# A change to a kernel

A Trainium2 kernel in raw Bass. Each change is traced through the code before it is run; then its result is given, and at the end why.

## The inputs

From the reference program:

~~~python
D_MODEL = 1024
BATCH = 1
SEQ = 256
DEPTH = 2
GRID_W = 64
CTX_LEN = 256
NA_HEADS = 8
NA_HEAD_DIM = 64
NA_WIDTH = NA_HEADS * NA_HEAD_DIM
NA_KR_MAX = 8
NA_KC = 16
SC_WIDTH = D_MODEL - NA_WIDTH
SC_CONV_W = 3
IN_WIDTH = 3 * NA_WIDTH + 3 * SC_WIDTH
CONF_CONV_W = 31
N_EXPERTS = 16
N_GROUPS = 4
EXPERTS_PER_GROUP = N_EXPERTS // N_GROUPS
TOP_K = 2
EXPERT_FF = 512
N_EVEN = (DEPTH + 1) // 2
N_ODD = DEPTH // 2
EPS = 1e-6
kernel_name = "hybrid_natten_shortconv_conformer_grouped_moe_dit"
SPLITS = [NA_WIDTH, 2 * NA_WIDTH, 3 * NA_WIDTH, 3 * NA_WIDTH + SC_WIDTH, 3 * NA_WIDTH + 2 * SC_WIDTH]
_drawn_inputs = setup_inputs
def setup_inputs(seed: int = 0) -> dict:
    key = jax.random.key(seed)
    ks = iter(jax.random.split(key, 32))
    nrm = lambda shape, s: jax.random.normal(next(ks), shape, jnp.float32) * s
    d = D_MODEL
    return {
        "x": nrm((BATCH, SEQ, d), 1.0),
        "c": nrm((BATCH, d), 1.0),
        "ctx": nrm((BATCH, CTX_LEN, d), 1.0),
        "c_ctx": nrm((d,), 1.0),
        "norm1_g": 1.0 + nrm((DEPTH, d), 0.02),
        "norm2_g": 1.0 + nrm((DEPTH, d), 0.02),
        "w_mod": nrm((DEPTH, d, 6 * d), 0.5 * d ** -0.5),
        "b_mod": nrm((DEPTH, 6 * d), 0.02),
        "na_w_in": nrm((N_EVEN, d, IN_WIDTH), d ** -0.5),
        "na_rpb": nrm((N_EVEN, NA_HEADS, 2 * NA_KR_MAX - 1, 2 * NA_KC - 1), 0.02),
        "sc_conv_w": nrm((N_EVEN, SC_CONV_W, SC_WIDTH), SC_CONV_W ** -0.5),
        "ab_w_out": nrm((N_EVEN, d, d), d ** -0.5),
        "cf_pw1_w": nrm((N_ODD, d, 2 * d), d ** -0.5),
        "cf_pw1_b": nrm((N_ODD, 2 * d), 0.02),
        "cf_dw_w": nrm((N_ODD, CONF_CONV_W, d), CONF_CONV_W ** -0.5),
        "cf_dw_b": nrm((N_ODD, d), 0.02),
        "cf_ln_g": 1.0 + nrm((N_ODD, d), 0.02),
        "cf_ln_b": nrm((N_ODD, d), 0.02),
        "cf_pw2_w": nrm((N_ODD, d, d), d ** -0.5),
        "cf_pw2_b": nrm((N_ODD, d), 0.02),
        "router_w": nrm((d, N_EXPERTS), d ** -0.5),
        "router_b": nrm((N_EXPERTS,), 0.01),
        "moe_w1": nrm((DEPTH, N_EXPERTS, d, EXPERT_FF), d ** -0.5),
        "moe_w3": nrm((DEPTH, N_EXPERTS, d, EXPERT_FF), d ** -0.5),
        "moe_w2": nrm((DEPTH, N_EXPERTS, EXPERT_FF, d), EXPERT_FF ** -0.5),
        "final_g": 1.0 + nrm((d,), 0.02),
    }
def setup_inputs(seed=0):
    import zlib
    import numpy as np
    out = dict(_drawn_inputs(seed))
    spreads = {}
    factors = {'na_rpb': 64.0,
     'cf_pw1_b': 5.407,
     'cf_ln_g': 16.992,
     'cf_ln_b': 7.218,
     'cf_pw2_b': 13.894,
     'final_g': 8.093}
    for name, (base, spread) in spreads.items():
        noise = np.random.default_rng([zlib.crc32(name.encode()), seed]).standard_normal(out[name].shape)
        drawn = base * np.exp(spread * noise) if base else spread * noise
        out[name] = __import__('jax').numpy.asarray(drawn.astype(out[name].dtype))
    for name, factor in factors.items():
        out[name] = (out[name] * factor).astype(out[name].dtype)
    return out
~~~

## The kernel

This version passes the check below. Parts that the changes do not touch are left out, as marked.

~~~python
from contextlib import ExitStack
import concourse.bass as bass
from concourse import mybir
F32 = mybir.dt.float32
F32R = mybir.dt.float32r
I32 = mybir.dt.int32
ALU = mybir.AluOpType
ACT = mybir.ActivationFunctionType
AX = mybir.AxisListType
P = 128
D = 1024
KC = D // P
SEQ = 256
CTX = 256
NT = SEQ // P
# ... lines 16 to 26 left out
EXPERTS = 16
GROUPS = 4
PER_GROUP = EXPERTS // GROUPS
FF = 512
FC = FF // P
TILES = GROUPS + 1
# ... lines 33 to 39 left out
W_GROUP = PER_GROUP * W_EXPERT
MOD_BLOCK = 768
MODS = 12
C_ID, C_TRI, C_ROW, C_SLOT, C_MASK, C_PRIO = 0, P, 2 * P, 2 * P + TILES * P, 2 * P + TILES * P + TILES, 0
C_PRIO = C_MASK + GRID_W
C_FLIP = C_PRIO + GROUPS
C_LOW = C_FLIP + P
C_OFF = C_LOW + PER_GROUP ** 2
C_N = C_OFF + PER_GROUP ** 2
R_C, R_CC, R_CONV, R_PW1, R_DWB, R_LNG, R_LNB = 0, 8, 16, 28, 44, 52, 60
R_N = 68
PE_TAPS = 13
BA, BB, BY, BT, BX = (0, 2), (1, 3), 4, 6, 7
def expert_order():
    out = []
    for e in range(PER_GROUP):
        out += [(e, "w1"), (e, "w3")]
        if e:
            out.append((e - 1, "w2"))
    return out + [(PER_GROUP - 1, "w2")]
def first_stream():
    out = []
# ... lines 62 to 66 left out
    def between(name_cols, mods_, per):
# ... lines 68 to 71 left out
        units = out[first:]
# ... lines 73 to 98 left out
FIRST = first_stream()
# ... lines 100 to 105 left out
SECOND_W = W_FIRST + GROUPS * W_GROUP
# ... lines 107 to 134 left out
    def __init__(self, L, g, sems, spill=None, spill_raw=None):
        self.L, self.g, self.sems, self.spill, self.spill_raw = L, g, sems, spill, spill_raw
# ... lines 137 to 144 left out
    def sem(self, name):
        return (self.sems if self.spill is None else self.spill)[name]
# ... lines 147 to 157 left out
def program(nc, x, c, ctx, c_ctx, norm1_g, norm2_g, w_mod, b_mod, na_w_in, na_rpb, sc_conv_w, ab_w_out,
            cf_pw1_w, cf_pw1_b, cf_dw_w, cf_dw_b, cf_ln_g, cf_ln_b, cf_pw2_w, cf_pw2_b, router_w, router_b,
            moe_w1, moe_w3, moe_w2, final_g, consts, bias_scratch, out):
    with ExitStack() as stack:
        def sb(name, shape, dt=F32):
            return stack.enter_context(nc.sbuf_tensor(name, shape, dt))
        def sem(name):
            return stack.enter_context(nc.semaphore(name))
# ... lines 166 to 168 left out
        xres = sb("xres", [P, NT, D])
        mods_at = nc.sbuf_base
        mods = sb("mods", [P, 6 * D])
        g2keep = sb("g2keep", [P, D])
        acc = sb("acc", [P, 2, UNIT])
        gB = sb("gB", [P, D])
        cst = sb("cst", [P, C_N])
        ones = sb("ones", [P, P])
# ... lines 177 to 179 left out
        rw = sb("rw", [P, KC, EXPERTS])
        rb = sb("rb", [P, EXPERTS])
# ... lines 182 to 187 left out
        def at(name, shape, kb, dt=F32, base=None):
            n = 4
            for s in shape[1:]:
                n *= s
            where = (arena if base is None else base) + int(kb * 1024)
            assert base is not None or int(kb * 1024) + n <= room, (name, kb, room)
            return nc.alloc_sbuf_tensor_at(name, shape, dt, offset=where)
# ... lines 195 to 210 left out
        cvT = at("cvT", [P, 4, SEQ], 60.25)
        catHi = at("catHi", [P, KC, SEQ], 64.5, F32R)
        catLo = at("catLo", [P, KC, SEQ], 0, F32R, base=mods_at)
        prob = at("prob", [P, 2, 512], 8)
        bias = at("bias", [P, 2, NT, SEQ], 12)
        probT = at("probT", [P, 2, 4, P], 24)
# ... lines 217 to 225 stand in the diff
        hid = at("hid", [P, FF], 28)
        hidThi = at("hidThi", [P, FC, P], 30, F32R)
        hidTlo = at("hidTlo", [P, FC, P], 32, F32R)
# ... lines 229 to 243 stand in the diff
        fTlo = at("fTlo", [P, KC, SEQ], 8, F32R)
        uT = at("uT", [P, KC, SEQ + 2 * PAD], 16)
        sq = at("sq", [P, KC, SEQ], 16)
        cT = at("cT", [P, KC, SEQ], 25)
        sg = at("sg", [P, 2, SEQ], 33)
        mB = at("mB", [P, SEQ], 35)
# ... lines 250 to 257 left out
        ps = stack.enter_context(nc.psum_tensor("ps", [P, 8, HALF], F32))
# ... lines 259 to 273 left out
        mod_copied = sem("mod_copied")
        mod_diag_set = sem("mod_diag_set")
        ones_set = sem("ones_set")
# ... lines 277 to 304 left out
        prob_T = sem("prob_T")
        probT_set = sem("probT_set")
        attended = sem("attended")
        a_rounded = sem("a_rounded")
        a_rest = sem("a_rest")
        x_mixed = sem("x_mixed")
# ... lines 311 to 316 stand in the diff
        y_clear = sem("y_clear")
        gathered = sem("gathered")
        layer_out = sem("layer_out")
        xg_rounded = sem("xg_rounded")
        xg_rest = sem("xg_rest")
        silu_set = sem("silu_set")
# ... lines 323 to 343 left out
        spill = [{n: sem(f"spill{L}_{n}") for n in SPILL_SEMS} for L in range(2)]
# ... lines 345 to 366 left out
        def _(eng):
# ... lines 368 to 370 left out
            def load_dense(stream, u0):
                for i, unit in enumerate(stream):
                    u = u0 + i
                    free(u)
                    if unit[0] == "mod":
                        _, v, k = unit
# ... lines 377 to 379 left out
                    else:
                        _, name, c0, h = unit
# ... lines 382 to 415 left out
            eng.dma_start(xres[:], x[0].rearrange("(t p) d -> p t d", p=P)).then_inc(x_in, 16)
# ... lines 417 to 427 left out
        def _(eng):
            nc.gpsimd.memset(ones[:], 1.0).then_inc(ones_set, 1)
# ... lines 430 to 457 left out
            for h in range(HEADS):
# ... lines 459 to 472 left out
                nc.gpsimd.tensor_tensor(full, full, mask, ALU.add).then_inc(bias_masked, 1)
# ... lines 474 to 489 left out
        def _(eng):
            A = nc.scalar
            def round_dense(u, n):
# ... lines 493 to 495 left out
                A.copy(whi[:, n % SPL, :], raw[:, u % RAW, :]).then_inc(w_rounded, 1)
            def round_turn(tn, pos, j):
                tn.loaded(eng, pos)
                tn.wait(eng, "w_used", j - SPL + 1)
                A.copy(whi[:, (MOE_W[tn.L] + j) % SPL, :], raw[:, (MOE_U[tn.L] + pos) % RAW, :]).then_inc(tn.sem("w_rounded"), 1)
            def copy_mod(b):
                for i in range(2):
                    eng.wait_ge(mod_spread, 2 * b + i + 1)
                    A.copy(mods[:, b * D + i * HALF:b * D + (i + 1) * HALF], ps[:, 6 + i, :]).then_inc(mod_copied, 1)
            def copy_cols(b):
                eng.wait_ge(mod_spread, spread_count(b))
                A.copy(mcols[:, (b - 6) * KC:(b - 5) * KC], ps[:, 6 + b % 2, 0:KC]).then_inc(mod_copied, 1)
            def norm(n, srcs, dsts):
                for i, (s, d) in enumerate(zip(srcs, dsts)):
                    A.activation(d, s, ACT.Square, accum_out=stat[:, 0, i:i + 1]).then_inc(squares, 1)
                eng.wait_ge(meansq, n)
                A.activation(stat[:, 2, 0:len(srcs)], stat[:, 1, 0:len(srcs)], ACT.Sqrt).then_inc(root, 1)
            units = [(u, unit) for u, unit in enumerate(FIRST)]
# ... lines 514 to 521 left out
            eng.dma_start(cst[:], consts).then_inc(consts_in, 16)
# ... lines 523 to 531 left out
            eng.dma_start(rw[:], router_w.rearrange("(k p) n -> p k n", p=P)).then_inc(small_in, 16)
            eng.dma_start(rb[:], router_b.partition_broadcast(P)).then_inc(small_in, 16)
            eng.wait_ge(rows_T, 1)
            A.activation(cols[:, 0:16], ps[:, 6, 0:16], ACT.Silu).then_inc(cols_set, 1)
            A.copy(cols[:, 16:R_N], ps[:, 6, 16:R_N]).then_inc(cols_set, 1)
            eng.wait_ge(rows_T, 2)
            A.copy(dwT[:].rearrange("p k t -> p (k t)"), ps[:, 7, 0:KC * TAPS]).then_inc(cols_set, 1)
            eng.wait_ge(cols_set, 3)
            eng.wait_ge(ones_set, 1)
            for k in range(KC):
                A.activation(ccB[:, k, :], ones[:], ACT.Copy, scale=cols[:, R_CC + k:R_CC + k + 1]).then_inc(cc_set, 1)
# ... lines 543 to 555 left out
            for n in range(4):
                tile_done(eng, n)
                A.copy(kT[:, n, :], ps[:, n % 4, :]).then_inc(proj_taken, 1)
                if n % 2 == 1:
                    round_upto(6 + n + 1)
            for n in range(8):
                blk, tile = n // 4, n % 4
                tile_done(eng, 4 + n)
                A.copy(vv[:, tile, blk * BLOCK:(blk + 1) * BLOCK], ps[:, n % 4, 0:BLOCK]).then_inc(proj_taken, 1)
# ... lines 565 to 575 left out
            for n in range(4):
                tile_done(eng, 16 + n)
                A.copy(gcT[:, n, :], ps[:, n % 4, 0:SEQ]).then_inc(proj_taken, 1)
# ... lines 579 to 582 left out
            for n in range(4):
                eng.wait_ge(b_set, n + 1)
                A.copy(catHi[:, 4 + n, :], gated[:, n % 2, :]).then_inc(b_rounded, 1)
            for n in range(16 + 1):
# ... lines 587 to 598 left out
                if n == 14:
                    copy_cols(7)
                if n >= 1:
# ... lines 602 to 605 left out
                    A.copy(probT[:, m % 2], ps[:, m % 2, :].rearrange("p (k n) -> p k n", k=4)).then_inc(probT_set, 1)
                    if m % 4 == 3:
                        hp = m // 4
                        eng.wait_ge(attended, m + 1)
                        A.copy(catHi[:, hp, :], ps[:, 2 + hp % 2, 0:SEQ]).then_inc(a_rounded, 1)
            round_upto(len(dense_units))
            copy_cols(8)
# ... lines 613 to 646 stand in the diff
                    A.activation(silu[:, e % 2, :], ps[:, BA[e % 2], :], ACT.Silu).then_inc(tn.sem("silu_set"), 1)
                def hidT_round(tn, e):
                    tn.wait(eng, "hid_T", e + 1)
                    A.copy(hidThi[:], ps[:, BT, :].rearrange("p (k n) -> p k n", k=4)).then_inc(tn.sem("hidT_rounded"), 1)
                def y_round(tn):
                    tn.wait(eng, "y_scaled", 1)
                    A.copy(yhi[:], yg[:]).then_inc(tn.sem("y_rounded"), 1)
                def mod_piece(g, s, i):
                    eng.wait_ge(mod_spread, g * 4 + (SPREADS + 2 * s + i + 1))
                    w = MOD_BLOCK // 2
                    A.copy(mods[:, bass.ds(2 * MOD_BLOCK * g + (MOD_BLOCK * s + i * w), w)], ps[:, BX, 0:w]).then_inc(mod_copied, 1)
# ... lines 658 to 673 left out
                with eng.Fori(0, GROUPS) as g:
                    turn(Turn(L, g, sems))
                    eng.wait_ge(gathered, g + (5 * L + 2))
                    for a in range(2):
                        A.copy(xghi[:, 4 * a:4 * a + 4, :], ps[:, a, :].rearrange("p (k n) -> p k n", k=4)).then_inc(xg_rounded, 1)
# ... lines 679 to 695 left out
            def round_second(k):
                while second and second[0][2] - SECOND_W < k:
                    _, u, n = second.pop(0)
# ... lines 699 to 730 left out
            for ch in range(KC):
# ... lines 732 to 736 left out
                A.copy(sThi[:, ch, :], sT[:, ch, :]).then_inc(s_rounded, 1)
# ... lines 738 to 742 left out
        def _(eng):
            V = nc.vector
            own = [0]
            def link(ins):
                own[0] += 1
                ins.then_inc(vec, 1)
                eng.wait_ge(vec, own[0])
            def rest_dense(u, n):
                eng.wait_ge(w_rounded, n + 1)
                V.tensor_tensor(wlo[:, n % SPL, :], raw[:, u % RAW, :], whi[:, n % SPL, :], ALU.subtract).then_inc(unit_done, 1)
            def sum_mod(u, b, k, ctx_too):
# ... lines 754 to 760 left out
                V.scalar_tensor_tensor(out=acc[:, b % 2, :], in0=raw[:, u % RAW, :], scalar=cols[:, R_C + k:R_C + k + 1],
                                       in1=acc[:, b % 2, :], op0=ALU.mult, op1=ALU.add).then_inc(unit_done, 1)
# ... lines 763 to 772 left out
            def units(count):
                for _ in range(count):
                    if todo:
                        u, unit = todo.pop(0)
                        if unit[0] == "w":
                            rest_dense(u, nw[0])
                            nw[0] += 1
                        else:
                            sum_mod(u, unit[1], unit[2], False)
            def mean_eps(n, count):
                eng.wait_ge(squares, n)
                V.tensor_scalar(stat[:, 1, 0:count], stat[:, 0, 0:count], 1.0 / D, EPS, ALU.mult, ALU.add).then_inc(meansq, 1)
# ... lines 785 to 787 left out
            def fold_gain(scale, n):
                eng.wait_ge(gb_in, 16 * n)
                V.scalar_tensor_tensor(out=scale, in0=scale, scalar=1.0, in1=gB[:], op0=ALU.add, op1=ALU.mult).then_inc(g_folded, 1)
                eng.wait_ge(g_folded, n)
            def modulated(dst, src, i, gain, shift):
                link(V.scalar_tensor_tensor(out=dst, in0=src, scalar=stat[:, 0, i:i + 1], in1=gain, op0=ALU.mult, op1=ALU.mult))
                V.tensor_tensor(dst, dst, shift, ALU.add).then_inc(h_set, 1)
# ... lines 795 to 807 left out
            eng.wait_ge(mod_copied, 4)
# ... lines 809 to 812 left out
            for i in range(4):
                for a in range(2):
# ... lines 815 to 818 left out
                    V.tensor_tensor(lo, ps[:, n, :].rearrange("p (k n) -> p k n", k=4), hi, ALU.subtract).then_inc(hT_rest, 1)
# ... lines 820 to 822 left out
            for n in range(4):
# ... lines 824 to 827 left out
                V.tensor_tensor(ghp[:, n, 1:SEQ + 1], ps[:, n % 4, 0:SEQ], gcT[:, n, :], ALU.mult).then_inc(proj_vec, 1)
# ... lines 829 to 839 left out
            for n in range(4):
# ... lines 841 to 843 left out
                V.tensor_tensor(gated[:, n % 2, :], ps[:, n % 4, 0:SEQ], cvT[:, n, :], ALU.mult).then_inc(b_set, 1)
                eng.wait_ge(b_rounded, n + 1)
                V.tensor_tensor(catLo[:, 4 + n, :], gated[:, n % 2, :], catHi[:, 4 + n, :], ALU.subtract).then_inc(proj_vec, 1)
            for n in range(16 + 1):
                if n < 16:
                    h, t = n // 2, n % 2
                    eng.wait_ge(scores, n + 1)
                    V.tensor_reduce(smx[:, 0, n % 2:n % 2 + 1], ps[:, 4 + n % 2, :], AX.X, ALU.max, negate=True).then_inc(biased, 1)
                if n >= 1:
# ... lines 853 to 855 left out
                    V.tensor_scalar(prob[:, m % 2, :], prob[:, m % 2, :], smx[:, 2, m % 2:m % 2 + 1], None, ALU.mult).then_inc(normed, 1)
                    if m % 4 == 3 and m >= 4:
                        hp = m // 4 - 1
                        eng.wait_ge(a_rounded, hp + 1)
                        V.tensor_tensor(catLo[:, hp, :], ps[:, 2 + hp % 2, 0:SEQ], catHi[:, hp, :], ALU.subtract).then_inc(a_rest, 1)
# ... lines 861 to 865 left out
            V.tensor_tensor(catLo[:, 3, :], ps[:, 3, 0:SEQ], catHi[:, 3, :], ALU.subtract).then_inc(a_rest, 1)
            def mix(n, base, gate, tmp, extra=None):
# ... lines 868 to 871 left out
                if extra is not None:
                    link(V.tensor_tensor(tmp[:, n % 2, :], src, extra[:, cols_], ALU.add))
                    src = tmp[:, n % 2, :]
                link(V.tensor_tensor(tmp[:, n % 2, :], src, gate[:, cols_], ALU.mult))
                V.tensor_tensor(xres[:, t, cols_], xres[:, t, cols_], tmp[:, n % 2, :], ALU.add).then_inc(x_mixed, 1)
            g1 = mods[:, 2 * D:3 * D]
            for n in range(8):
                if n == 2:
                    upto(32)
                mix(n, PROJ["out"], g1, ytmp)
# ... lines 882 to 891 stand in the diff
                    units(8)
                (SCO, SEL, PAIR, GRP, EQ, W4, ONE, RANK, T1, GSEL, GATE, POS, RR, T2) = range(14)
                def r(i, n=EXPERTS):
                    return rt[:, i, :, 0:n]
                def grp(i):
# ... lines 897 to 905 stand in the diff
                s_j = sel.unsqueeze(2).broadcast_to(full)
                q0, q1 = pairs[:, 0], pairs[:, 1]
                wide = [P, NT * GROUPS, PER_GROUP ** 2]
                off = cst[:, C_OFF:C_OFF + PER_GROUP ** 2].unsqueeze(1).broadcast_to(wide)
                low = cst[:, C_LOW:C_LOW + PER_GROUP ** 2].unsqueeze(1).broadcast_to(wide)
                groups = rt[:, GRP, :, 0:GROUPS]
                link(V.tensor_tensor(by_pair(q0), s_i, s_j, ALU.add))
                V.tensor_tensor(by_pair(q1), s_j, s_i, ALU.is_ge).then_inc(vec, 1)
                own[0] += 1
                link(V.tensor_tensor(q0, q0, off, ALU.add))
                V.tensor_reduce(rt[:, RANK].rearrange("p t n -> p (t n)")[:, 0:NT * GROUPS], q0, AX.X, ALU.max).then_inc(vec, 1)
                own[0] += 1
                link(V.tensor_tensor(q1, q1, low, ALU.mult))
                link(V.tensor_tensor(by_pair(q0), s_j, s_i, ALU.is_gt))
                gsc = rt[:, RANK].rearrange("p t n -> p (t n)")[:, 0:NT * GROUPS].rearrange("p (t g) -> p t g", t=NT)
                link(V.tensor_reduce(r(EQ, 1), gsc, AX.X, ALU.max))
                link(V.tensor_tensor(r(W4, GROUPS), gsc, r(EQ, 1).broadcast_to([P, NT, GROUPS]), ALU.is_equal))
                prio = cst[:, C_PRIO:C_PRIO + GROUPS].unsqueeze(1).broadcast_to([P, NT, GROUPS])
                V.tensor_tensor(q0, q0, q1, ALU.max).then_inc(vec, 1)
                own[0] += 1
                link(V.tensor_tensor(r(W4, GROUPS), r(W4, GROUPS), prio, ALU.mult))
                link(V.tensor_reduce(r(EQ, 1), r(W4, GROUPS), AX.X, ALU.max))
# ... lines 928 to 947 stand in the diff
                link(V.tensor_tensor(r(T1, GROUPS), r(ONE, GROUPS), prio, ALU.mult))
                link(V.tensor_reduce(r(T2, 1), r(T1, GROUPS), AX.X, ALU.add))
                link(V.tensor_scalar(r(T2, 1), r(T2, 1), -float(P), float(P * GROUPS), ALU.mult, ALU.add))
                link(V.tensor_scalar(r(W4, 1), r(POS, 1), P - 0.5, None, ALU.is_gt))
                link(V.tensor_scalar(r(T1, 1), r(T2, 1), -1.0, float(P * GROUPS - P), ALU.mult, ALU.add))
                link(V.tensor_tensor(r(T1, 1), r(T1, 1), r(W4, 1), ALU.mult))
# ... lines 954 to 959 stand in the diff
                link(V.tensor_tensor(rt[:, RR, 0, 4:8], rt[:, RR, 0, 0:GROUPS], cst[:, C_PRIO:C_PRIO + GROUPS], ALU.mult))
                link(V.tensor_reduce(rt[:, RR, 1, 1:2], rt[:, RR, 0, 4:8], AX.X, ALU.add))
# ... lines 962 to 982 stand in the diff
                    V.tensor_tensor(wlo[:, n % SPL, :], raw[:, (MOE_U[L] + pos) % RAW, :], whi[:, n % SPL, :],
                                    ALU.subtract).then_inc(tn.sem("unit_done"), 1)
                def mod_diag(g, s):
                    if s == 0:
                        eng.wait_ge(mod_copied, SPREADS)
                    eng.wait_ge(mod_spread, g * 4 + (SPREADS - 4 + 2 * (s + 1)))
                    n = MOD_BLOCK // P
                    V.tensor_tensor(acc[:, s, 0:MOD_BLOCK].rearrange("p (k n) -> p k n", k=n),
                                    ident.unsqueeze(1).broadcast_to([P, n, P]),
                                    mcols[:, bass.ds(g * 2 * n + s * n, n)].unsqueeze(2).broadcast_to([P, n, P]),
                                    ALU.mult).then_inc(mod_diag_set, 1)
                def y_scale(tn):
                    tn.wait(eng, "w_used", 0 if tn.spill is None else W_GROUP)
                    V.tensor_tensor(yg[:].rearrange("p (a n) -> p a n", a=2), ps[:, BY:BY + 2, :],
                                    g2keep[:].rearrange("p (a n) -> p a n", a=2), ALU.mult).then_inc(tn.sem("y_scaled"), 1)
                def y_remainder(tn):
                    tn.wait(eng, "y_rounded", 1)
                    V.tensor_tensor(ylo[:], yg[:], yhi[:], ALU.subtract).then_inc(tn.sem("y_rest"), 1)
                def x_add(tn, i):
# ... lines 1002 to 1004 left out
                    V.tensor_tensor(dst, dst, ps[:, XBANK[i], :], ALU.add).then_inc(tn.sem("x_added"), 1)
                def set_spread(column):
                    return V.tensor_scalar(spread[:], posB[:], column, None, ALU.is_equal)
                def hid_mul(tn, e):
# ... lines 1009 to 1014 left out
                    V.scalar_tensor_tensor(out=hid[:], in0=silu[:, e % 2, :], scalar=gate, in1=ps[:, BB[e % 2], :],
                                           op0=ALU.mult, op1=ALU.mult).then_inc(tn.sem("hid_set"), 1)
# ... lines 1017 to 1020 left out
                def turn(tn):
                    looped = tn.spill is None
                    for pos, (kind, j) in enumerate(tn.stream()):
# ... lines 1024 to 1035 left out
                        if looped:
# ... lines 1037 to 1039 left out
                            if j == SCATTER[3] + 6:
                                set_spread(cst[:, bass.ds(tn.g + C_SLOT, 1)]).then_inc(vec, 1)
                        rest_turn(tn, pos, j)
                    hidT_remainder(tn, PER_GROUP - 1)
                eng.wait_ge(g2_kept, L + 1)
                with eng.Fori(0, GROUPS) as g:
                    turn(Turn(L, g, sems))
                    for a in range(2):
                        eng.wait_ge(xg_rounded, g * 2 + (10 * L + 3 + a))
                        V.tensor_tensor(xglo[:, 4 * a:4 * a + 4, :], ps[:, a, :].rearrange("p (k n) -> p k n", k=4),
                                        xghi[:, 4 * a:4 * a + 4, :], ALU.subtract).then_inc(xg_rest, 1)
# ... lines 1051 to 1058 left out
                with eng.If(over > 0):
                    tn = spill_turn(L)
                    set_spread(cst[:, C_SLOT + GROUPS:C_SLOT + GROUPS + 1]).then_inc(spread_set, 1)
# ... lines 1062 to 1075 left out
            eng.wait_ge(mod_copied, SPREADS + 4 * GROUPS)
# ... lines 1077 to 1085 left out
            for t in range(NT):
                for a in range(2):
# ... lines 1088 to 1091 left out
                    V.tensor_tensor(lo, ps[:, 2 * t + a, :].rearrange("p (k n) -> p k n", k=4), hi, ALU.subtract).then_inc(hT_rest, 1)
            link(V.memset(uT[:, :, 0:PAD], 0.0))
            link(V.memset(uT[:, :, PAD + SEQ:], 0.0))
            def conv(c0, until):
                first = own[0]
                for i, tap in enumerate(range(PE_TAPS, TAPS)):
                    for m in range(2):
                        ch = c0 + m
                        src, w = uT[:, ch, tap:tap + SEQ], dwT[:, ch, tap:tap + 1]
                        if i:
                            eng.wait_ge(vec, first + 2 * i + m - 1)
# ... lines 1103 to 1107 left out
                        ins.then_inc(vec, 1)
# ... lines 1109 to 1112 left out
                for m in range(2):
                    ch = c0 + m
                    eng.wait_ge(vec, own[0] - 1 + m)
                    eng.wait_ge(diag_used, PE_TAPS * (ch + 1))
                    V.tensor_tensor(cT[:, ch, :], cT[:, ch, :], ps[:, ch, 0:SEQ], ALU.add).then_inc(conv_set, 1)
            for j in range(4):
                for m in range(2):
                    ch = 2 * j + m
                    eng.wait_ge(proj_taken, 20 + ch + 1)
                    V.scalar_tensor_tensor(out=uT[:, ch, PAD:PAD + SEQ], in0=ps[:, ch, 0:SEQ],
                                           scalar=cols[:, R_PW1 + ch:R_PW1 + ch + 1], in1=sg[:, ch % 2, :],
                                           op0=ALU.add, op1=ALU.mult).then_inc(gate_set, 1)
# ... lines 1125 to 1129 left out
            V.tensor_tensor(cT[:], cT[:], mB[:].unsqueeze(1).broadcast_to([P, KC, SEQ]), ALU.subtract).then_inc(centred, 1)
            eng.wait_ge(centred, 1)
            eng.wait_ge(ln_sum, 2)
            V.tensor_scalar(mB[:], ps[:, BX, 0:SEQ], 1.0 / D, EPS, ALU.mult, ALU.add).then_inc(centred, 1)
            eng.wait_ge(root, 4)
            link(V.reciprocal(mB[:], rB[:]))
            for q in range(4):
                V.tensor_tensor(cT[:, 2 * q:2 * q + 2, :], cT[:, 2 * q:2 * q + 2, :],
                                mB[:].unsqueeze(1).broadcast_to([P, 2, SEQ]), ALU.mult).then_inc(centred, 1)
            for ch in range(KC):
                eng.wait_ge(s_rounded, ch + 1)
                V.tensor_tensor(sTlo[:, ch, :], sT[:, ch, :], sThi[:, ch, :], ALU.subtract).then_inc(s_rest, 1)
# ... lines 1142 to 1154 left out
        def _(eng):
# ... lines 1156 to 1160 left out
            def spread_mod(b):
# ... lines 1162 to 1167 left out
                for i in range(2):
                    T.matmul(ps[:, 6 + i, :], ones[:], acc[:, b % 2, i * HALF:(i + 1) * HALF], start=True, stop=True).then_inc(mod_spread, 1)
            def spread_cols(b):
                eng.wait_ge(mod_copied, 12 if b < 8 else spread_count(b - 2))
                last_u = max(u for u, unit in enumerate(FIRST) if unit[0] == "mod" and unit[1] == b)
                eng.wait_ge(unit_done, last_u + 1)
                for k in range(KC):
                    ins = T.matmul(ps[:, 6 + b % 2, k:k + 1], acc[:, b % 2, k * P:(k + 1) * P], ones[:, 0:1],
                                   start=True, stop=True)
                ins.then_inc(mod_spread, 1)
            eng.wait_ge(consts_in, 16)
            eng.wait_ge(rows_in, 16 * 9)
            T.transpose(ps[:, 6, 0:R_N], stage[:], cst[0:R_N, C_ID:C_ID + R_N]).then_inc(rows_T, 1)
# ... lines 1181 to 1200 left out
            eng.wait_ge(mod_copied, 4)
# ... lines 1202 to 1309 left out
            for n in range(16):
# ... lines 1311 to 1319 left out
                if n == 6:
                    spread_cols(6)
                if n == 12:
                    spread_cols(7)
                eng.wait_ge(probT_set, n + 1)
                hp, lo = h // 2, (h % 2) * DH
                if n % 4 == 0 and hp >= 2:
                    eng.wait_ge(a_rest, hp - 1)
                for q in range(4):
                    ins = T.matmul(ps[lo:lo + DH, 2 + hp % 2, t * P:(t + 1) * P], vv[:, q, h * DH:(h + 1) * DH],
# ... lines 1330 to 1344 stand in the diff
                    eng.wait_ge(h_set, 4 + 4 * L + t + 1)
                    for a in range(2):
                        for k in range(4):
                            ins = T.transpose(ps[:, 2 * t + a, k * P:(k + 1) * P],
                                              htok[:, t, (4 * a + k) * P:(4 * a + k + 1) * P], ident)
                        ins.then_inc(h_T, 1)
# ... lines 1351 to 1362 stand in the diff
                T.matmul(ps[:, BX, 68:72], tri, one(1), start=True, stop=False)
# ... lines 1364 to 1392 stand in the diff
                    if i == 0:
                        tn.wait(eng, "y_rest", 1)
                        if L == 0 and tn.spill is None:
                            eng.wait_ge(mod_copied, tn.g * 4 + SPREADS)
                    elif XBANK[i] == XBANK[i - 1]:
                        tn.wait(eng, "x_added", i)
# ... lines 1399 to 1402 left out
                def transpose_hidden(tn, e):
                    tn.wait(eng, "hid_set", e + 1)
                    for k in range(FC):
                        ins = T.transpose(ps[:, BT, k * P:(k + 1) * P], hid[:, k * P:(k + 1) * P], ident)
                    ins.then_inc(tn.sem("hid_T"), 1)
                def mod_piece(tn, s, i):
# ... lines 1409 to 1413 left out
                    if not (s == 0 and i == 0):
                        eng.wait_ge(mod_copied, g * 4 + (SPREADS + 2 * s + i))
                    w = MOD_BLOCK // 2
                    T.matmul(ps[:, BX, 0:w], ones[:], acc[:, s, i * w:(i + 1) * w], start=True, stop=True).then_inc(mod_spread, 1)
# ... lines 1418 to 1547 left out
def spread_count(b):
    return 2 * (b + 1) if b < 6 else 12 + b - 5
SPREADS = spread_count(MODS - 1)
PROJ = {"out": 28, "pw1": 36, "pw2": 36 + 16}
def tile_ends():
    out, tiles, units = [], 0, 0
    for per, blocks in ((2, 2), (4, 2), (2, 2), (2, 2), (2, 2), (2, 2), (2, 4), (2, 8), (2, 4)):
        for _ in range(blocks):
            if units == W_FIRST:
                units = SECOND_W
# ... lines 1558 to 1601 left out
~~~

## The check

Each version is built for the chip and then run in the instruction-level simulator with its race detector on. The run must end, and the outputs must be finite and agree with the reference within bounds. A version can fail by a data race, a semaphore race, a deadlock, NaN or inf, wrong values, a read of memory that it has not written, or a refusal by the build. The simulator fills memory that was never written with NaN and refuses most reads of bytes that still belong to an earlier tile. The race detector takes semaphore waits and drains, with what follows from them, as order. Queue order serves between TensorE's matmuls and transposes, except in the row-tile case below; on another engine it does not order a compute instruction's write after an earlier compute instruction's read, whatever the distance. It also counts as data races, when nothing orders them, two engines on one PSUM bank and 32-partition quadrant, reads included; two matmuls from different row tiles of one tiling mode into one bank and quadrant; and two Pool instructions in which different Q7 cores both read or both write the same 16 partitions, the cores being counted from each operand's start partition. A wait on an engine's compute instruction covers its earlier compute instructions. Most reads of SBUF or PSUM bytes last written under another tensor's name are refused, padding included.

## Change 1, to the kernel above

~~~diff
--- before.py
+++ after.py
@@ -217,9 +217,7 @@
         gated = at("gated", [P, 2, SEQ], 28)
         smx = at("smx", [P, 3, 2], 30)
         ytmp = at("ytmp", [P, 2, BLOCK], 30.5)
-        hhi = at("hhi", [P, NT, D], 0, F32R)
-        hlo = at("hlo", [P, NT, D], 8, F32R)
-        htok = at("htok", [P, NT, D], 16)
+        htok = at("htok", [P, NT, D], 0)
         xghi = at("xghi", [P, KC, P], 16, F32R)
         xglo = at("xglo", [P, KC, P], 20, F32R)
         silu = at("silu", [P, 2, FF], 24)
@@ -229,15 +227,14 @@
         yg = at("yg", [P, D], 34)
         yhi = at("yhi", [P, D], 38, F32R)
         ylo = at("ylo", [P, D], 42, F32R)
-        pick = at("pick", [P, NT, TILES * P], 46, F32R)
+        pick = at("pick", [P, NT, TILES * P], 46)
         spread = at("spread", [P, SEQ], 51, F32R)
         posB = at("posB", [P, SEQ], 52)
         gslot = at("gslot", [P, TILES, EXPERTS], 53)
         gspill = at("gspill", [P, PER_GROUP], 53.5)
         diag = at("diag", [P, NT, P], 54)
         rt = at("rt", [P, 14, NT, EXPERTS], 55)
-        gatehi = at("gatehi", [P, NT, EXPERTS], 57, F32R)
-        gatelo = at("gatelo", [P, NT, EXPERTS], 57.25, F32R)
+        scoT = at("scoT", [EXPERTS, SEQ], 58.5)
         pairs = at("pairs", [P, 2, NT * GROUPS, PER_GROUP ** 2], 57.5)
         hTr = at("hTr", [P, KC, SEQ], 60)
         fThi = at("fThi", [P, KC, SEQ], 0, F32R)
@@ -311,6 +308,7 @@
         g2_kept = sem("g2_kept")
         vec = sem("vec")
         routed = sem("routed")
+        pick_set = sem("pick_set")
         route_pe = sem("route_pe")
         route_act = sem("route_act")
         flag_set = sem("flag_set")
@@ -613,34 +611,28 @@
             copy_cols(9)
             def experts(L):
                 eng.wait_ge(x_mixed, (L + 1) * 8)
+                norm(2 + 2 * L, [xres[:, 0], xres[:, 1]], [htok[:, 0], htok[:, 1]])
                 if L == 0:
                     eng.wait_ge(mod_copied, 12)
-                    A.copy(g2keep[:], mods[:, 5 * D:6 * D]).then_inc(g2_kept, 1)
-                else:
-                    A.copy(g2keep[:], mods[:, 5 * D:6 * D]).then_inc(g2_kept, 1)
-                norm(2 + 2 * L, [xres[:, 0], xres[:, 1]], [htok[:, 0], htok[:, 1]])
+                A.copy(g2keep[:], mods[:, 5 * D:6 * D]).then_inc(g2_kept, 1)
                 for t in range(NT):
                     for a in range(2):
                         n = 8 + 8 * L + 2 * t + a
                         eng.wait_ge(h_T, n + 1)
                         A.copy(hTr[:, 4 * a:4 * a + 4, t * P:(t + 1) * P],
                                ps[:, 2 * t + a, :].rearrange("p (k n) -> p k n", k=4)).then_inc(hT_rounded, 1)
-                eng.wait_ge(route_pe, 4 * L + 1)
-                A.activation(rt[:, 0].rearrange("p t n -> p (t n)"), ps[:, BX, 0:NT * EXPERTS], ACT.Sigmoid) \
-                 .then_inc(route_act, 1)
-                for t in range(NT):
-                    A.copy(hhi[:, t, :], htok[:, t, :]).then_inc(route_act, 1)
-                eng.wait_ge(routed, 3 * L + 2)
-                A.copy(gatehi[:], rt[:, 10]).then_inc(route_act, 1)
-                eng.wait_ge(route_pe, 4 * L + 3)
-                A.copy(posB[:], ps[:, BT, 0:SEQ]).then_inc(route_act, 1)
-                eng.wait_ge(route_pe, 4 * L + 4)
-                A.copy(gslot[:].rearrange("p t n -> p (t n)"), ps[:, BX, 0:TILES * EXPERTS]).then_inc(route_act, 1)
+                eng.wait_ge(route_pe, 5 * L + 1)
+                A.activation(scoT[:], ps[0:EXPERTS, BX, P:P + SEQ], ACT.Sigmoid).then_inc(route_act, 1)
+                if L == 0:
+                    copy_cols(10)
                 eng.wait_ge(gathered, 5 * L + 1)
                 for a in range(2):
                     A.copy(xghi[:, 4 * a:4 * a + 4, :], ps[:, a, :].rearrange("p (k n) -> p k n", k=4)).then_inc(xg_rounded, 1)
+                eng.wait_ge(route_pe, 5 * L + 4)
+                A.copy(posB[:], ps[:, BT, 0:SEQ]).then_inc(route_act, 1)
+                eng.wait_ge(route_pe, 5 * L + 5)
+                A.copy(gslot[:].rearrange("p t n -> p (t n)"), ps[:, BX, 0:TILES * EXPERTS]).then_inc(route_act, 1)
                 if L == 0:
-                    copy_cols(10)
                     copy_cols(11)
                 def silu_of(tn, e):
                     tn.wait(eng, "w_used", W13[e] + 4)
@@ -882,10 +874,12 @@
                 if n >= 2:
                     units(2)
             def experts(L):
+                fold_gain(mods[:, 4 * D:5 * D], [2, 4][L])
+                if L == 0:
+                    units(3)
                 mean_eps([6, 10][L], 2)
                 inv_root([2, 5][L], 2)
                 eng.wait_ge(x_mixed, 8 * (L + 1))
-                fold_gain(mods[:, 4 * D:5 * D], [2, 4][L])
                 for t in range(NT):
                     modulated(htok[:, t, :], xres[:, t, :], t, mods[:, 4 * D:5 * D], mods[:, 3 * D:4 * D])
                 if L == 0:
@@ -897,9 +891,10 @@
                     return rt[:, i].rearrange("p t (g e) -> p t g e", e=PER_GROUP)
                 def by_pair(tile):
                     return tile.rearrange("p n (i j) -> p n i j", i=PER_GROUP)
-                eng.wait_ge(route_act, 6 * L + 1)
+                sco = ps[:, BX, 0:NT * EXPERTS].rearrange("p (t n) -> p t n", t=NT)
+                eng.wait_ge(route_pe, 5 * L + 2)
                 eng.wait_ge(small_in, 32)
-                link(V.tensor_tensor(r(SEL), r(SCO), rb[:].unsqueeze(1).broadcast_to([P, NT, EXPERTS]), ALU.add))
+                link(V.tensor_tensor(r(SEL), sco, rb[:].unsqueeze(1).broadcast_to([P, NT, EXPERTS]), ALU.add))
                 sel = rt[:, SEL].rearrange("p t (g e) -> p (t g) e", e=PER_GROUP)
                 full = [P, NT * GROUPS, PER_GROUP, PER_GROUP]
                 s_i = sel.unsqueeze(3).broadcast_to(full)
@@ -928,20 +923,16 @@
                 link(V.tensor_tensor(r(ONE, GROUPS), r(W4, GROUPS), r(EQ, 1).broadcast_to([P, NT, GROUPS]), ALU.is_equal))
                 V.tensor_reduce(rt[:, T1].rearrange("p t (g e) -> p (t g) e", e=PER_GROUP), by_pair(q0), AX.X, ALU.add) \
                  .then_inc(routed, 1)
-                eng.wait_ge(routed, 3 * L + 1)
+                eng.wait_ge(routed, 2 * L + 1)
                 link(V.tensor_scalar(r(GSEL), r(T1), 1.5, None, ALU.is_lt))
                 one_b = rt[:, ONE, :, 0:GROUPS].unsqueeze(3).broadcast_to([P, NT, GROUPS, PER_GROUP])
                 link(V.tensor_tensor(grp(GSEL), grp(GSEL), one_b, ALU.mult))
-                link(V.tensor_tensor(r(T1), r(GSEL), r(SCO), ALU.mult))
+                link(V.tensor_tensor(r(T1), r(GSEL), sco, ALU.mult))
                 link(V.tensor_reduce(r(T2, 1), r(T1), AX.X, ALU.add))
                 link(V.reciprocal(r(EQ, 1), r(T2, 1)))
                 V.tensor_tensor(r(GATE), r(T1), r(EQ, 1).broadcast_to([P, NT, EXPERTS]), ALU.mult).then_inc(routed, 1)
-                for t in range(NT):
-                    eng.wait_ge(route_act, 6 * L + t + 2)
-                    V.tensor_tensor(hlo[:, t, :], htok[:, t, :], hhi[:, t, :], ALU.subtract).then_inc(vec, 1)
-                    own[0] += 1
-                eng.wait_ge(routed, 3 * L + 2)
-                eng.wait_ge(route_pe, 4 * L + 2)
+                eng.wait_ge(routed, 2 * L + 2)
+                eng.wait_ge(route_pe, 5 * L + 3)
                 cnt = ps[:, BX, 64:64 + 3 * GROUPS]
                 link(V.tensor_tensor(r(T1, GROUPS), cnt[:, 0:2 * GROUPS].rearrange("p (t g) -> p t g", t=NT), r(ONE, GROUPS), ALU.mult))
                 link(V.tensor_reduce(r(POS, 1), r(T1, GROUPS), AX.X, ALU.add))
@@ -954,6 +945,9 @@
                 link(V.tensor_tensor(r(T2, 1), r(T2, 1), r(T1, 1), ALU.add))
                 link(V.tensor_tensor(r(POS, 1), r(POS, 1), r(T2, 1), ALU.add))
                 for t in range(NT):
+                    V.tensor_scalar(pick[:, t, :], cst[:, C_ROW:C_ROW + TILES * P], rt[:, POS, t, 0:1], None, ALU.is_equal) \
+                     .then_inc(pick_set, 1)
+                for t in range(NT):
                     link(V.tensor_scalar(diag[:, t, :], ident, rt[:, POS, t, 0:1], None, ALU.mult))
                 link(V.tensor_scalar(rt[:, RR, 0, 0:GROUPS], cnt[:, 2 * GROUPS:3 * GROUPS], P + 0.5, None, ALU.is_gt))
                 link(V.tensor_reduce(rt[:, RR, 1, 0:1], rt[:, RR, 0, 0:GROUPS], AX.X, ALU.add))
@@ -962,21 +956,17 @@
                 link(V.tensor_scalar(rt[:, RR, 1, 2:3], rt[:, RR, 1, 0:1], float(GROUPS), None, ALU.mult))
                 link(V.tensor_tensor(rt[:, RR, 1, 1:2], rt[:, RR, 1, 2:3], rt[:, RR, 1, 1:2], ALU.subtract))
                 V.tensor_copy(flag[:], rt[:, RR, 1, 0:2]).then_inc(flag_set, 1)
-                eng.wait_ge(route_act, 6 * L + 4)
-                for t in range(NT):
-                    link(V.tensor_scalar(pick[:, t, :], cst[:, C_ROW:C_ROW + TILES * P], rt[:, POS, t, 0:1], None, ALU.is_equal))
-                V.tensor_tensor(gatelo[:], rt[:, GATE], gatehi[:], ALU.subtract).then_inc(routed, 1)
                 V.memset(spread[:].bitcast(F32), 0.0).then_inc(y_clear, 1)
                 V.memset(ps[:, BY:BY + 2, :], 0.0).then_inc(y_clear, 1)
                 if L == 0:
                     units(len(todo))
-                eng.wait_ge(route_act, 6 * L + 6)
-                link(V.tensor_reduce(gspill[:], gslot[:, GROUPS, :].rearrange("p (g e) -> p e g", e=PER_GROUP), AX.X, ALU.add))
                 eng.wait_ge(y_clear, 2 * L + 2)
                 for a in range(2):
                     eng.wait_ge(xg_rounded, 10 * L + a + 1)
                     V.tensor_tensor(xglo[:, 4 * a:4 * a + 4, :], ps[:, a, :].rearrange("p (k n) -> p k n", k=4),
                                     xghi[:, 4 * a:4 * a + 4, :], ALU.subtract).then_inc(xg_rest, 1)
+                eng.wait_ge(route_act, 3 * L + 3)
+                link(V.tensor_reduce(gspill[:], gslot[:, GROUPS, :].rearrange("p (g e) -> p e g", e=PER_GROUP), AX.X, ALU.add))
                 def rest_turn(tn, pos, j):
                     n = MOE_W[L] + j
                     tn.wait(eng, "w_rounded", j + 1)
@@ -1330,15 +1320,16 @@
                                    probT[:, n % 2, q, :], start=(q == 0), stop=(q == 3))
                 ins.then_inc(attended, 1)
             eng.wait_ge(a_rest, 4)
-            spread_cols(8)
             def after_mix(base, x0):
                 def free(n):
                     if n - base >= 4:
                         eng.wait_ge(x_mixed, x0 + n - base - 3)
                 return free
-            for _ in range(4):
+            for i in range(4):
                 block_right(lambda k, part, t: (catHi, catLo)[part][:, k, t * P:(t + 1) * P], range(NT), four,
                             after_mix(PROJ["out"], 0))
+                if i == 0:
+                    spread_cols(8)
             spread_cols(9)
             def experts(L):
                 for t in range(NT):
@@ -1351,12 +1342,15 @@
                 eng.wait_ge(small_in, 32)
                 eng.wait_ge(mod_copied, spread_count(9))
                 eng.wait_ge(hT_rounded, 8 + 8 * L + 4)
+                for k in range(KC):
+                    ins = T.matmul(ps[0:EXPERTS, BX, P:P + SEQ], rw[:, k, :], hTr[:, k, :], start=(k == 0), stop=(k == KC - 1))
+                ins.then_inc(route_pe, 1)
+                eng.wait_ge(route_act, 3 * L + 1)
                 for t in range(NT):
-                    for k in range(KC):
-                        ins = T.matmul(ps[:, BX, t * EXPERTS:(t + 1) * EXPERTS], hTr[:, k, t * P:(t + 1) * P], rw[:, k, :],
-                                       start=(k == 0), stop=(k == KC - 1))
+                    ins = T.transpose(ps[:, BX, t * EXPERTS:(t + 1) * EXPERTS], scoT[:, t * P:(t + 1) * P],
+                                      cst[0:EXPERTS, C_ID:C_ID + EXPERTS])
                 ins.then_inc(route_pe, 1)
-                eng.wait_ge(routed, 3 * L + 1)
+                eng.wait_ge(routed, 2 * L + 1)
                 one = lambda t: rt[:, 6, t, 0:GROUPS]
                 tri = cst[:, C_TRI:C_TRI + P]
                 T.matmul(ps[:, BX, 64:68], tri, one(0), start=True, stop=True)
@@ -1364,29 +1358,30 @@
                 T.matmul(ps[:, BX, 68:72], ones[:], one(0), start=False, stop=True)
                 T.matmul(ps[:, BX, 72:76], ones[:], one(0), start=True, stop=False)
                 T.matmul(ps[:, BX, 72:76], ones[:], one(1), start=False, stop=True).then_inc(route_pe, 1)
+                def gather(tile):
+                    for k in range(KC):
+                        dst = ps[:, k // 4, (k % 4) * P:(k % 4 + 1) * P]
+                        for t in range(NT):
+                            sel = pick[:, t, bass.ds(tile * P, P)] if not isinstance(tile, int) else pick[:, t, tile * P:(tile + 1) * P]
+                            ins = T.matmul(dst, htok[:, t, k * P:(k + 1) * P], sel, start=(t == 0), stop=(t == NT - 1))
+                    ins.then_inc(gathered, 1)
+                if L == 0:
+                    spread_cols(10)
+                eng.wait_ge(pick_set, 2 * L + 2)
+                gather(0)
                 eng.wait_ge(flag_set, L + 1)
+                eng.wait_ge(mod_copied, spread_count(10))
                 for t in range(NT):
                     ins = T.matmul(ps[:, BT, t * P:(t + 1) * P], ones[:], diag[:, t, :], start=True, stop=True)
                 ins.then_inc(route_pe, 1)
-                eng.wait_ge(routed, 3 * L + 3)
+                eng.wait_ge(routed, 2 * L + 2)
                 for tile in range(TILES):
                     dst = ps[:, BX, tile * EXPERTS:(tile + 1) * EXPERTS]
-                    for i in range(2 * NT):
-                        t, g_ = i // 2, (gatehi, gatelo)[i % 2]
-                        ins = T.matmul(dst, pick[:, t, tile * P:(tile + 1) * P], g_[:, t, :], start=(i == 0), stop=(i == 2 * NT - 1))
+                    for t in range(NT):
+                        ins = T.matmul(dst, pick[:, t, tile * P:(tile + 1) * P], rt[:, 10, t, :], start=(t == 0), stop=(t == NT - 1))
                 ins.then_inc(route_pe, 1)
-                def gather(tile):
-                    for k in range(KC):
-                        dst = ps[:, k // 4, (k % 4) * P:(k % 4 + 1) * P]
-                        for i in range(2 * NT):
-                            t, part = i // 2, (hhi, hlo)[i % 2]
-                            sel = pick[:, t, bass.ds(tile * P, P)] if not isinstance(tile, int) else pick[:, t, tile * P:(tile + 1) * P]
-                            ins = T.matmul(dst, part[:, t, k * P:(k + 1) * P], sel, start=(i == 0), stop=(i == 2 * NT - 1))
-                    ins.then_inc(gathered, 1)
-                eng.wait_ge(route_act, 6 * L + 6)
-                gather(0)
                 if L == 0:
-                    spread_cols(10)
+                    eng.wait_ge(route_act, 3)
                     spread_cols(11)
                 def scatter(tn, i):
                     t, half = i // 2, i % 2
~~~

### Trace

1. The hunks in order.
 - Tiles: `hhi` and `hlo` go; `htok` moves from 16 to 0 KiB; `pick` becomes F32; `gatehi` and `gatelo` go; `scoT` [16, 256] arrives at 58.5 KiB.
 - Semaphore: `pick_set` is new.
 - ScalarE: `norm` precedes the `g2keep` copy; the sigmoid reads 16 partitions of bank `BX` into `scoT`; `copy_cols(10)` moves up; the `posB` and `gslot` copies follow the `xghi` rounding.
 - VectorE: `fold_gain` moves up and `units(3)` is added; `sco` is a PSUM view of `BX`; `routed` drops to two increments per layer; `pick` is made earlier; the `gspill` reduce moves down.
 - TensorE: `spread_cols(8)` moves into the block loop; scores are made transposed, then turned by two transposes; `route_pe` has five increments per layer; `gather(0)` and `spread_cols(10)` move up; gather and gate matmuls lose their hi/lo halves.

2. Space near `scoT`. `rt` is 14*2*16*4 = 1792 bytes from 55 KiB, ending at 56.75. `pairs` is 2*8*16*4 = 1024 bytes, 57.5 to 58.5. `scoT` is 256*4 = 1024 bytes, 58.5 to 59.5. `hTr` begins at 60. `pick` is 2*640*4 = 5120 bytes, 46 to 51, where `spread` starts. None of these overlap.

3. `htok` at 0 to 8 KiB. In the expert phase the printed tiles start at 16 KiB or above, so the gathers in the group loop can still read `htok`. `fThi` is also at 0 to 8 KiB. If the conformer norm passes through `htok`, the rounding into `fThi` would overwrite rows that TensorE still has to transpose. The lines naming that norm's destination (1077 to 1085, 679 to 695) are left out, so this stays undecided.

4. `norm` before the gain copy. The squares write `htok` after `x_mixed` reaches 8(L+1); VectorE overwrites it only after `squares`, through `mean_eps`. Does the earlier `fold_gain` lose the order that the old ScalarE wait on `mod_copied` 12 gave it? For L = 0, TensorE runs `spread_cols(6)` at attention step 6, which waits `mod_copied` 12, and later steps feed the VectorE attention and mix loops. For L = 1, VectorE waits `mod_copied` at `SPREADS + 4 * GROUPS`. The copies precede it in both layers.

5. `spread_cols(8)` after the first out block. It writes bank 6; attention uses banks 0 to 5. Its `unit_done` need was met before any out block in the old order, since mix 0 waits for that block. Moving it later adds no cycle.

6. `route_act` counts. Per layer ScalarE gives sigmoid, `posB`, `gslot`: 3L+1, 3L+2, 3L+3. TensorE waits 3L+1 before the transposes; VectorE waits 3L+3 before `gspill`; for L = 0 `spread_cols(11)` waits 3. These agree.

7. `route_pe` counts. The increments are transposed scores (5L+1), transposes (5L+2), counts (5L+3), `posB` matmuls (5L+4) and `gslot` matmuls (5L+5). ScalarE waits 1, 4, 5 and VectorE waits 2, 3. `routed` gives 2L+1 at the `T1` reduce and 2L+2 at `GATE`. `pick_set` gives two per layer, and the wait is 2L+2. All agree.

8. Is there a cycle around `spread_cols(10)`? TensorE needs block 10's units on VectorE. VectorE reaches `units(len(todo))` after needing only `route_pe` 5L+3, already issued before `spread_cols(10)`. ScalarE waits in `copy_cols(10)` and has already run `round_upto(len(dense_units))`. No cycle appears.

9. New operands. Scores: stationary `rw[:, k, :]` [128, 16], moving `hTr[:, k, :]` [128, 256], output on 16 partitions, columns 128 to 383 of one bank. Transposes: `scoT[:, t * P:(t + 1) * P]` [16, 128] with a 16x16 identity gives [128, 16]. `scoT` is wholly written by the sigmoid. `htok` and `pick` are both F32 in the gather. `sco` is the only PSUM input in each VectorE instruction using it, as the Trainium skill's PSUM page requires.

10. Bank `BX` = 7 during routing. The sigmoid reads it, and TensorE waits `route_act` 3L+1 before transposing into it: ordered. VectorE waits `route_pe` 5L+2 before the first read of `sco`, the `SEL` add: ordered behind the transposes. That add precedes the `T1` reduce by links, so it is finished before `routed` 2L+1.

11. The second read of `sco`. VectorE's order is:
 - `V.tensor_reduce(rt[:, T1]...)` with `.then_inc(routed, 1)`, giving 2L+1;
 - `eng.wait_ge(routed, 2 * L + 1)`;
 - the `is_lt` for `GSEL`, then `grp(GSEL)` times `one_b`;
 - `link(V.tensor_tensor(r(T1), r(GSEL), sco, ALU.mult))`, reading `ps[:, 7, 0:32]` on all 128 partitions.

 TensorE's order is `eng.wait_ge(routed, 2 * L + 1)`, then `T.matmul(ps[:, BX, 64:68], tri, one(0), start=True, stop=True)` and four more matmuls into columns 68 to 75 of bank 7, on all partitions.

 For L = 0, `routed` reaches 1 at the reduce. It frees both engines together: VectorE has two small instructions before its bank 7 read, while TensorE starts writing bank 7. Does anything else hold TensorE? Its next wait comes after the fifth matmul. Does anything hold VectorE? Its wait for `route_pe` 5L+3 stands after the `GATE` multiply, so the read precedes that wait. Nothing orders the pair.

12. Would disjoint columns excuse it? The Trainium skill's PSUM page states that a TensorE write and a VectorE read in one bank and quadrant collide even at disjoint columns, and the check counts that as a data race. The old code read `r(SCO)` from SBUF here, so TensorE had bank 7 alone. With L = 1 the same pair meets at `routed` 3.

13. Remaining places. `cnt` is read after `route_pe` 5L+3. The next TensorE write to bank 7 is the gate group, behind `routed` 2L+2, `pick_set` and `flag_set`. `flag_set` comes after VectorE's last read of `cnt`, in the `P + 0.5` compare, so this pair is ordered. The gather's banks 0 and 1 were last read by the `hTr` rounding, which TensorE awaited through `hT_rounded`.

14. Weighing. The bank 7 collision of step 11 depends on no left-out line, exists in both layers, and occurs early in the first expert phase. The `htok`/`fThi` question lies after it and stays open. The counts, shapes and space that could be checked hold. The forecast is a data race: VectorE's second read of `sco` against TensorE's count matmuls in bank `BX`.

Verdict before the run: it fails with a data race (chance of passing: 4 in 100).

### Result

The version failed with a data race.

~~~text
PsumBankConflict: PSUM bank conflict (core 0): DVE READ(ps) and the earlier PE WRITE(ps) both use PSUM bank 7, partitions 0-31, and nothing orders them: the earlier instruction is PE instruction #1176 and engine DVE is only synchronized with PE instructions through #1171.
Prior Instruction I-6704 :  PE Matmult out=[dt.float32@ps_set+3656:[[4096, 128], [1, 4]]] in=[dt.float32@rt_90_set+208:[[448, 128], [1, 4]], dt.float32@ones_set:[[128, 128], [1, 128]]] start_tensor_calc=False stop_tensor_calc=True tile_size=(128, 128) tile_position=(0, 0)  update:S[route_pe]++1
Current Instruction I-3773 : DVE TensorTensor wait:S[vec]>=62 out=[dt.float32@rt_90_set+256:[[448, 128], [1, 32]]] in=[dt.float32@rt_90_set+288:[[448, 128], [1, 32]], dt.float32@ps_set+3584:[[4096, 128], [1, 32]]] op=AluOpType.mult  update:S[vec]++1
~~~

## Trying a fix

Step 11 found it: PE #1176 is the fifth count matmul (3656 - 3584 = columns 72 to 75), the DVE instruction multiplies GSEL by `sco`, and #1171 ends the transposes. The repair must take scores from SBUF before `routed` 2L+1; `rt` slot SCO stands free.

~~~diff
--- before.py
+++ after.py
@@ -895,5 +895,6 @@
                 eng.wait_ge(route_pe, 5 * L + 2)
                 eng.wait_ge(small_in, 32)
-                link(V.tensor_tensor(r(SEL), sco, rb[:].unsqueeze(1).broadcast_to([P, NT, EXPERTS]), ALU.add))
+                link(V.tensor_copy(r(SCO), sco))
+                link(V.tensor_tensor(r(SEL), r(SCO), rb[:].unsqueeze(1).broadcast_to([P, NT, EXPERTS]), ALU.add))
                 sel = rt[:, SEL].rearrange("p t (g e) -> p (t g) e", e=PER_GROUP)
                 full = [P, NT * GROUPS, PER_GROUP, PER_GROUP]
@@ -928,5 +929,5 @@
                 one_b = rt[:, ONE, :, 0:GROUPS].unsqueeze(3).broadcast_to([P, NT, GROUPS, PER_GROUP])
                 link(V.tensor_tensor(grp(GSEL), grp(GSEL), one_b, ALU.mult))
-                link(V.tensor_tensor(r(T1), r(GSEL), sco, ALU.mult))
+                link(V.tensor_tensor(r(T1), r(GSEL), r(SCO), ALU.mult))
                 link(V.tensor_reduce(r(T2, 1), r(T1), AX.X, ALU.add))
                 link(V.reciprocal(r(EQ, 1), r(T2, 1)))
~~~

The copy is now VectorE's only read of `sco`; it follows `route_pe` 5L+2 and finishes before `routed` 2L+1 frees the count matmuls, in both layers. `link` keeps the `vec` count, and no space is added. The main risk is step 3's open question: `htok` and `fThi` share 0 to 8 KiB, and a later norm in left-out lines may meet that overlap. The other printed waits hold, so a pass is likelier than not. Chance of passing: 76 in 100.

The patched version passed the check.

The run confirms that the pair in bank 7 is gone and that no other fault shows in the simulator; the patched version was not run on a chip. The patch cures the fault. Reading the scores from SBUF was not the only repair: the wait for `route_pe` 5L+3, placed before the `T1` multiply, would also order that read, after the count matmuls. The added `tensor_copy` gives up only the direct use of `sco` in the `SEL` add and the `T1` multiply; the scores still come through the transposes. The overlap that the forecast feared did not fail the run.

## Why change 1 failed

The `routed` increment orders TensorE's count matmuls only after the VectorE reads of bank `BX` that lie before it; a later read has to wait for those matmuls, as the reads of `cnt` do through `route_pe` 5L+3. The change made `sco` a view of that bank with one read on each side of the increment. Before the change the multiply read `r(SCO)` from SBUF, filled by ScalarE's sigmoid, so VectorE did not touch the bank there.

A chip would be exposed too: the Trainium skill's PSUM page says a TensorE write and a VectorE read in one bank and quadrant collide even at disjoint columns, raising an error and mostly returning wrong data.

The trace in hindsight. The forecast was right, and steps 11 and 12 decided it. Step 3 rested on left-out lines, and step 5's claim about a cycle partly did. The patched version's pass, with `htok` still at 0 KiB, settles step 3's doubt for the simulator.

To carry over. When a change replaces an SBUF copy by a direct PSUM view, follow the view through all its reads, and check that each read is ordered, before or after, against every other engine's access to that bank and quadrant, reads included and whatever the columns.
